# A change to a kernel

A Trainium2 kernel in raw Bass. Each change is traced through the code before it is run; then its result is given, and at the end why.

## The inputs

From the reference program:

~~~python
D_MODEL = 1024
BATCH = 1
SEQ = 512
DEPTH = 2
EPS = 1e-6
RWKV_HEADS = 8
RWKV_HEAD_DIM = 64
RWKV_DIM = RWKV_HEADS * RWKV_HEAD_DIM
DECAY_LORA = 64
AAA_LORA = 64
GATE_LORA = 160
RWKV_IN = 3 * RWKV_DIM + DECAY_LORA + AAA_LORA + GATE_LORA
GN_EPS = 64e-5
MLA_HEADS = 4
MLA_NOPE = 64
MLA_ROPE = 32
MLA_QK = MLA_NOPE + MLA_ROPE
MLA_V = 64
MLA_DIM = MLA_HEADS * MLA_V
Q_LORA = 192
KV_LORA = 128
MLA_IN = Q_LORA + KV_LORA + MLA_ROPE
ROPE_THETA = 10000.0
Q_BLOCK = 128
GMLP_GROUPS = 4
GMLP_GROUP_DIM = 64
GMLP_DIM = GMLP_GROUPS * GMLP_GROUP_DIM
CHUNK = 128
GMLP_IN = 2 * GMLP_DIM
N_IN = RWKV_IN + MLA_IN + GMLP_IN
D_MIX = RWKV_DIM + MLA_DIM + GMLP_DIM
MEM_TOKENS = 256
MEM_HEADS = 4
MEM_HEAD_DIM = 64
MEM_DIM = MEM_HEADS * MEM_HEAD_DIM
N_GROUPS = 4
EXPERTS_PER_GROUP = 8
N_EXPERTS = N_GROUPS * EXPERTS_PER_GROUP
TOP_K = 2
D_EXPERT = 512
MOE_BLOCK = 128
kernel_name = 'hybrid_rwkv7_mla_gmlp_memxattn_hmoe'
~~~

The reference program's inputs, by name, type and shape:

~~~text
x: float32 [1, 512, 1024]
mem: float32 [1, 256, 1024]
positions: int32 [1, 512]
norm_mix_g: float32 [2, 1024]
w_in: float32 [2, 1024, 2688]
shift_mu: float32 [2, 1824]
rwkv_w0: float32 [2, 512]
rwkv_w_up: float32 [2, 64, 512]
rwkv_a0: float32 [2, 512]
rwkv_a_up: float32 [2, 64, 512]
rwkv_g_up: float32 [2, 160, 512]
rwkv_k_k: float32 [2, 512]
rwkv_k_a: float32 [2, 512]
rwkv_r_k: float32 [2, 8, 64]
rwkv_ln_g: float32 [2, 512]
rwkv_ln_b: float32 [2, 512]
mla_q_norm_g: float32 [2, 192]
mla_w_uq: float32 [2, 192, 384]
mla_kv_norm_g: float32 [2, 128]
mla_w_ukv: float32 [2, 128, 512]
mla_q_g: float32 [2, 96]
mla_k_g: float32 [2, 96]
gmlp_v_norm_g: float32 [2, 256]
gmlp_ws: float32 [2, 4, 128, 128]
gmlp_b: float32 [2, 4, 128]
w_out: float32 [2, 1024, 1024]
mem_norm_g: float32 [1024]
mem_w_kv: float32 [1024, 512]
mem_k_g: float32 [64]
norm_mem_g: float32 [2, 1024]
mem_w_q: float32 [2, 1024, 256]
mem_q_g: float32 [2, 64]
mem_w_o: float32 [2, 256, 1024]
norm_ffn_g: float32 [2, 1024]
moe_w_group: float32 [2, 1024, 4]
moe_b_group: float32 [2, 4]
moe_w_expert: float32 [2, 1024, 32]
moe_b_expert: float32 [2, 32]
moe_w1: float32 [2, 32, 1024, 512]
moe_w3: float32 [2, 32, 1024, 512]
moe_w2: float32 [2, 32, 512, 1024]
~~~

## The kernel

This version passes the check below. Parts that the changes do not touch are left out, as marked.

~~~python
import numpy as np
import concourse.bass as bass
from concourse import mybir
from contextlib import ExitStack
F32 = mybir.dt.float32
I32 = mybir.dt.int32
ALU = mybir.AluOpType
ACT = mybir.ActivationFunctionType
AX = mybir.AxisListType.X
P = 128
DEPTH, SEQ, D = 2, 512, 1024
NT = SEQ // P
# ... lines 13 to 15 left out
RH, RN = 8, 64
# ... lines 17 to 51 left out
def build(nc, xT_d, memT_d, pos_d, inv_d, colp_d, memcol_d, w_in_d, lora_d, gup_d, gup2_d, wuq_d, wukv_d, wsT_d,
          gb_d, w_out_d, wkv_d, wm_d, wr_d, br_d, we_d, out_d):
    ctx = ExitStack()
    with ctx:
# ... lines 56 to 81 left out
        B = [ctx.enter_context(nc.psum_tensor(f"bank{i}", [P, 512], F32)) for i in range(8)]
# ... lines 83 to 91 left out
        before = sb("before", [P, P])
# ... lines 93 to 96 left out
        lvl = sb("lvl", [P, 5, 32])
# ... lines 98 to 153 left out
        with nc.Block() as block:
# ... lines 155 to 164 left out
            def _(eng):
# ... lines 166 to 168 left out
                def keep(t, pattern, base, cm, op, other):
                    g(eng.affine_select(out=t, in_=t, compare_op=op, fill=other, base=base, pattern=pattern,
# ... lines 171 to 192 left out
                for L in range(5):
                    b = 2 << L
                    v = wide[:, L, :].rearrange("p (a j) -> p a j", j=b)
                    keep(v, [[-2 * b, 64 // b], [0, b]], 0, 1, ALU.is_ge, 0.0)
                    keep(v, [[2 * b, 64 // b], [0, b]], b, -1, ALU.is_gt, 0.0)
                for R in (slice(0, 64), slice(64, P)):
                    odd = slice(R.start // 2, R.stop // 2)
                    g(eng.tensor_copy(lvl[R, :, :], wide[R, 0:5, odd]))
                    g(eng.tensor_copy(pair[R, :], wide[R, 5, odd]))
                    g(eng.tensor_copy(eye[R, :], ident[R, R]))
# ... lines 203 to 209 left out
                g(eng.iota(slot_iota[:, :], pattern=[[1, SEQ]], base=0, channel_multiplier=0,
                           allow_small_or_imprecise_dtypes=True))
                g(eng.iota(slot0[:, :], pattern=[[CAP, NE]], base=0, channel_multiplier=0,
# ... lines 213 to 218 left out
            def _(eng):
# ... lines 220 to 224 left out
                v(eng.tensor_tensor(ang.rearrange("p (i j) -> p i j", i=NT),
                                    pf.unsqueeze(2).to_broadcast([P, NT, HALF]),
                                    small[:, 0:HALF].unsqueeze(1).to_broadcast([P, NT, HALF]), ALU.mult))
# ... lines 228 to 314 left out
        with nc.Fori(0, DEPTH) as layer:
# ... lines 316 to 341 left out
            def norm_spread(eng, n0):
                eng.wait_ge(s_rr, n0 + 1)
                for i in range(NT):
                    last = nc.tensor.transpose(B[4][:, i * P:(i + 1) * P],
                                               rs4[:, i:i + 1].to_broadcast([P, P]), ident[:, :])
# ... lines 347 to 371 left out
            def head_spread(out, src):
                for e in range(2):
                    last = nc.tensor.matmul(out[RN * e:RN * (e + 1), :], src[:, e:e + 1].to_broadcast([P, RN]),
# ... lines 375 to 415 left out
            with nc.Block() as block:
# ... lines 417 to 432 left out
                def _(eng):
# ... lines 434 to 436 left out
                    for i in range(NT):
                        v = head_give[:, :, :].rearrange("p c (e n) -> p c e n", e=2)
                        g(eng.affine_select(out=v, in_=v, compare_op=ALU.not_equal, fill=1.0, base=-32 * i,
# ... lines 440 to 505 left out
                def _(eng):
# ... lines 507 to 542 left out
                    v(eng.tensor_tensor(chunks(X5), chunks(X5),
                                        small[:, 0:16].unsqueeze(2).to_broadcast([P, 16, P]), ALU.subtract))
# ... lines 545 to 622 left out
                        for k in range(KD):
                            if n == 0:
                                eng.wait_ge(s_h, k + 1)
                            last = nc.tensor.matmul(B[n % 4][0:w, :], ins_units[unit][:, k, u0:u0 + w], hT[:, k, :],
                                                    start=k == 0, stop=k == KD - 1)
                        last.then_inc(s_pj, 1)
                        if n in between:
                            between[n]()
                    eng.wait_ge(s_win[5], 16)
                    for i in range(NT):
                        n = NTILE + i
                        eng.wait_ge(s_pad, n - 3)
                        for k in range(KD):
                            last = nc.tensor.matmul(B[n % 4][:, 0:288], hT[:, k, i * P:(i + 1) * P],
                                                    ins_units[5][:, k, :], start=k == 0, stop=k == KD - 1)
                        last.then_inc(s_pj, 1)
                        if n in between:
                            between[n]()
            big = [ring[:, n, :].rearrange("p (h m t) -> p h m t", h=RH, m=4) for n in range(2)]
            XU = [ring_view(2, 1024 * n, 1024).rearrange("p (h t) -> p h t", h=RH) for n in range(2)]
            XUc = ring_view(2, 2048, 1024).rearrange("p (h t) -> p h t", h=2 * RH)
            XLc = ring_view(2, 3072, 1024).rearrange("p (h t) -> p h t", h=2 * RH)
            h_flat = hT[:, :, :].rearrange("p k t -> p (k t)")
            Vt, Bt, Kt = [[h_flat[:, 512 * (3 * n + q):512 * (3 * n + q) + 512] for n in range(2)] for q in range(3)]
            T1c = ring_view(4, 1280, 512).rearrange("p (h t) -> p h t", h=2 * RH)
            T1j = ring_view(4, 1792, 1024).rearrange("p (h t) -> p h t", h=2 * RH)
            Wm = [ap.rearrange("p (h t) -> p h t", h=RH) for ap in (ring_view(4, 0, 512), h_flat[:, 3584:4096])]
            Um = ring_view(4, 512, 512).rearrange("p (h t) -> p h t", h=RH)
            ST = ring_view(5, 0, 256).rearrange("p (c t) -> p c t", c=RC)
            Stmp = ring_view(4, 1024, 256).rearrange("p (c t) -> p c t", c=RC)
            STb = [ap.rearrange("p (c t) -> p c t", c=RC) for ap in (ring_view(4, 3328, 512), h_flat[:, 3072:3584])]
            s_bz, s_wb, s_kv = sem("state_blocks_zeroed"), sem("tril_ak_v"), sem("state_kv")
            s_wbc = sem("tril_ak_v_copied")
            s_tr, s_tc = sem("chunk_transposed"), sem("chunk_copied")
            s_g4, s_gm = sem("products_done"), sem("products_masked")
            s_a0, s_am = sem("a_products_done"), sem("a_products_kept")
            s_xi, s_xz = sem("inverse_start_by_pool"), sem("inverse_zeroed")
            s_x0, s_xt, s_xc = sem("inverse_start"), sem("inverse_flipped"), sem("inverse_flip_copied")
            s_xd, s_xe = sem("inverse_flipped_by_dve"), sem("inverse_diagonal_copied")
            s_t1, s_tm, s_u1, s_xa = sem("level_a"), sem("level_a_masked"), sem("level_b"), sem("level_added")
            s_w, s_wc, s_u, s_uc = sem("w_done"), sem("w_copied"), sem("u_done"), sem("u_copied")
            s_y, s_yc, s_st, s_stc = sem("y_done"), sem("y_copied"), sem("state_done"), sem("state_kept")
            HALVES = (slice(0, 64), slice(64, P))
            def odd(ap, L):
                return ap.rearrange("p h (a two j) -> p h a two j", two=2, j=2 << L)[:, :, :, 1, :]
            def odd1(ap, L):
                return ap.rearrange("p (a two j) -> p a two j", two=2, j=2 << L)[:, :, 1, :]
            def packed(ap, L):
                return ap.rearrange("p (h a j) -> p h a j", h=4, j=2 << L)
            def packed1(ap, L):
                return ap.rearrange("p (a j) -> p a j", j=2 << L)
            def four(ap):
                return ap.rearrange("p (h t) -> p h t", h=4)
            def quarter(ap, q):
                return ap[:, 4 * q:4 * q + 4, :]
            def start_block(eng, step, s):
                for R in HALVES:
                    step(eng.tensor_tensor(even(XLc[R, RH * s:RH * s + RH, :]), even(big[s][R, :, 0, R]),
                                           pair[R, :].unsqueeze(1).to_broadcast([64, RH, 32]), ALU.mult))
                x = even(XLc[:, RH * s:RH * s + RH, :])
                return eng.tensor_tensor(x, x, even1(eye[:, :]).unsqueeze(1).to_broadcast([P, RH, 32]), ALU.add)
            def even(ap):
                return ap.rearrange("p h (a two) -> p h a two", two=2)[:, :, :, 0]
            def even1(ap):
                return ap.rearrange("p (a two) -> p a two", two=2)[:, :, 0]
            with nc.Block() as block:
                @block.tensor
                def _(eng):
                    def outputs(n):
                        s, tok = n % 2, slice(n * P, (n + 1) * P)
                        for c in range(RC):
                            o = slice(c * P, (c + 1) * P)
                            if n:
                                nc.tensor.matmul(B[6 + s][:, o], STb[s][:, c, :], rT[:, c, tok], start=True,
                                                 stop=False)
                            for m, Z in ((3, fours(Vt[s])), (2, fours(flat(Um)))):
                                for e in range(2):
                                    rows = slice(64 * e, 64 * e + 64)
                                    last = nc.tensor.matmul(B[6 + s][rows, o], Z[:, c, rows],
                                                            big[s][:, 2 * c + e, m, :], start=n == 0 and m == 3,
# ... lines 703 to 709 stand in the diff
                        for s in range(2):
                            n = n0 + s
                            tok = slice(n * P, (n + 1) * P)
                            for c in range(RC):
                                g = RH * n + 2 * c
                                if n0 and s and c == 0:
                                    eng.wait_ge(s_yc, 2)
                                for e in range(2):
                                    rows = slice(64 * e, 64 * e + 64)
                                    last = nc.tensor.matmul(B[6 * s + e][:, c * P:(c + 1) * P], AT[rows, c, tok],
                                                            BT[rows, c, tok], start=True, stop=True)
                                if c == RC - 1:
                                    last.then_inc(s_a0, 1)
                                if g >= 4:
                                    eng.wait_ge(s_gm, g - 2)
                                for m, (lt, rt) in enumerate(((kT, AT), (BT, rT), (kT, rT))):
                                    for e in range(2):
                                        rows = slice(64 * e, 64 * e + 64)
                                        last = nc.tensor.matmul(B[2 + (g + e) % 4][:, m * P:(m + 1) * P],
                                                                lt[rows, c, tok], rt[rows, c, tok], start=True,
                                                                stop=True)
                                last.then_inc(s_g4, 1)
                        eng.wait_ge(s_am, 2 * n0 + 4)
                        for s in range(2):
                            n = n0 + s
                            tok = slice(n * P, (n + 1) * P)
                            for q, src in enumerate((vT, BT, kT)):
                                i = 3 * n + q
                                if i >= 2:
                                    eng.wait_ge(s_tc, i - 1)
                                for c in range(RC):
                                    last = nc.tensor.transpose(B[i % 2][:, c * P:(c + 1) * P], src[:, c, tok],
                                                               ident[:, :])
                                last.then_inc(s_tr, 1)
# ... lines 744 to 772 stand in the diff
                                                           XU[s][0:64, 4 * (q % 2) + i, 0:64], ident[0:64, 0:64])
                            last.then_inc(s_xt, 1)
                            for i in range(4):
                                last = nc.tensor.matmul(B[q][0:64, i * 64:(i + 1) * 64],
                                                        big[s][64:128, 4 * (q % 2) + i, 0, 0:64],
# ... lines 778 to 784 stand in the diff
                                                        T1j[0:64, 4 * q + i, :], start=True, stop=True)
                            last.then_inc(s_u1, 1)
                        if n0 == 0:
                            eng.wait_ge(s_xz, 1)
                        for s in range(2):
                            for h in range(RH):
                                last = nc.tensor.matmul(B[s][:, h * 64:(h + 1) * 64], big[s][:, h, 1, :],
                                                        Vt[s][:, h * 64:(h + 1) * 64], start=True, stop=True)
                            last.then_inc(s_wb, 1)
# ... lines 794 to 800 stand in the diff
                                    last = nc.tensor.matmul(B[4][:, c * P:(c + 1) * P], AT[:, c, tok],
                                                            STb[n % 2][:, c, :], start=True, stop=True)
                                last.then_inc(s_w, 1)
                            if s:
                                outputs(n - 1)
                            if n < NT - 1:
                                for h in range(RH):
                                    rows = slice(64 * (h % 2), 64 * (h % 2) + 64)
                                    hs = slice(h * 64, (h + 1) * 64)
                                    last = nc.tensor.matmul(B[5][rows, (h // 2) * 64:(h // 2) * 64 + 64],
                                                            Kt[s][:, hs], Vt[s][:, hs], start=True, stop=True)
                                last.then_inc(s_kv, 1)
                            if n:
                                eng.wait_ge(s_wc, n)
                            else:
                                eng.wait_ge(s_wbc, 1)
                            for h in range(RH):
                                last = nc.tensor.matmul(B[2][:, h * 64:(h + 1) * 64], XU[s][:, h, :], Wm[s][:, h, :],
                                                        start=True, stop=True)
                            last.then_inc(s_u, 1)
                            eng.wait_ge(s_uc, n + 1)
                            if n < NT - 1:
                                for h in range(RH):
                                    rows = slice(64 * (h % 2), 64 * (h % 2) + 64)
                                    last = nc.tensor.matmul(B[3][rows, (h // 2) * 64:(h // 2) * 64 + 64],
                                                            Bt[s][:, h * 64:(h + 1) * 64], Um[:, h, :], start=True,
                                                            stop=True)
                                last.then_inc(s_st, 1)
                        outputs(n0 + 1)
                @block.gpsimd
                def _(eng):
                    eng.memset(STb[0], 0.0).then_inc(s_bz, 1)
                    eng.memset(STb[1], 0.0).then_inc(s_bz, 1)
# ... lines 834 to 840 stand in the diff
                                              .unsqueeze(1).to_broadcast([64, 2 * RH, 32])))
                        eng.wait_ge(s_am, 2 * n0 + 2)
                        start_block(eng, g, 0).then_inc(s_xi, 1)
                        eng.wait_ge(s_xi, n0 // 2 + 1)
                        if n0 == 0:
                            g(eng.memset(XU[0][64:128, :, 0:64], 0.0))
                            g(eng.memset(XU[1][64:128, :, 0:64], 0.0))
                            eng.sem_inc(s_xz, 1)
                @block.scalar
                def _(eng):
                    for n0 in (0, 2):
                        if n0:
                            eng.wait_ge(s_y, n0)
                        for s in range(2):
                            eng.wait_ge(s_a0, n0 + s + 1)
                            for e in range(2):
                                eng.activation(big[s].rearrange("p (c two) m t -> p two c m t", two=2)[:, e, :, 0, :],
                                               four(B[6 * s + e][:, :]), ACT.Copy).then_inc(s_am, 1)
                        for i in range(3 * n0, 3 * n0 + 6):
                            dst = (Vt, Bt, Kt)[i % 3][(i // 3) % 2]
# ... lines 861 to 867 stand in the diff
                            last.then_inc(s_xe, 1)
                        for q in range(4):
                            eng.wait_ge(s_xt, 2 * n0 + q + 1)
                            eng.activation(quarter(XLc, q)[0:64], four(B[4 + q][0:64, 0:256]),
                                           ACT.Copy).then_inc(s_xc, 1)
                        for s in range(2):
                            eng.wait_ge(s_wb, n0 + s + 1)
                            eng.activation(flat(Wm[s]), B[s][:, :], ACT.Copy).then_inc(s_wbc, 1)
                        for s in range(2):
                            n = n0 + s
                            eng.wait_ge(s_u, n + 1)
                            eng.activation(flat(Um), B[2][:, :], ACT.Copy).then_inc(s_uc, 1)
                            if s:
                                eng.wait_ge(s_y, n)
                                eng.activation(rT[:, :, (n - 1) * P:n * P], fours(B[6][:, :]),
                                               ACT.Copy).then_inc(s_yc, 1)
                        eng.wait_ge(s_y, n0 + 2)
                        eng.activation(rT[:, :, (n0 + 1) * P:(n0 + 2) * P], fours(B[7][:, :]),
                                       ACT.Copy).then_inc(s_yc, 1)
                @block.vector
                def _(eng):
                    v = vch.on(eng)
                    k = 0
                    for n0 in (0, 2):
                        if n0:
                            eng.wait_ge(s_y, n0)
                        def start_flip(s):
                            return eng.transpose(XUc[:, RH * s:RH * s + RH, :].rearrange("p h t -> p (h t)"),
                                                 XLc[:, RH * s:RH * s + RH, :].rearrange("p h t -> p (h t)"))
                        for s in range(2):
                            n = n0 + s
                            for h in range(RH):
                                g = RH * n + h
                                eng.wait_ge(s_g4, g // 2 + 1)
                                eng.tensor_tensor(big[s][:, h, 1:4, :],
                                                  B[2 + g % 4][:, 0:3 * P].rearrange("p (m t) -> p m t", m=3),
                                                  mask4[:, 1:4, :], ALU.mult).then_inc(s_gm, 1)
                                if s and h == 5:
                                    eng.wait_ge(s_xi, n0 // 2 + 1)
                                    start_flip(0).then_inc(s_x0, 1)
# ... lines 908 to 945 stand in the diff
                            n = n0 + s
                            if n:
                                eng.wait_ge(s_w, n)
                                eng.wait_ge(s_wbc, n + 1)
                                eng.tensor_tensor(flat(Wm[s]), B[4][:, :], flat(Wm[s]), ALU.add).then_inc(s_wc, 1)
                            if n == NT - 1:
                                continue
                            eng.wait_ge(s_kv, n + 1)
                            kv, bu = [B[b][:, 0:256].rearrange("p (c t) -> p c t", c=RC) for b in (5, 3)]
                            if n:
                                v(eng.tensor_tensor(Stmp, kv, ST[:, :, :], ALU.add))
                            else:
                                v(eng.tensor_copy(Stmp, kv))
                                eng.wait_ge(s_bz, 2)
                            eng.wait_ge(s_st, n + 1)
                            v(eng.tensor_tensor(Stmp, bu, Stmp, ALU.add))
                            for e in range(2):
                                rows = slice(64 * e, 64 * e + 64)
                                last = eng.tensor_tensor(STb[(n + 1) % 2][rows, :, 64 * e:64 * e + 64], Stmp[rows],
                                                         fexp[rows, :, n:n + 1].to_broadcast([64, RC, RN]), ALU.mult)
                            last.then_inc(s_stc, 1)
                            if n < NT - 2:
                                v(eng.tensor_tensor(ST[:, :, :], Stmp,
                                                    fexp[:, :, n:n + 1].to_broadcast([P, RC, RN]), ALU.mult))
            s_gn1, s_gn2, s_gn3, s_gn4 = sem("gn_mean"), sem("gn_centred"), sem("gn_squared"), sem("gn_var")
            s_gn5, s_gn6, s_gg = sem("gn_root"), sem("gn_factors"), sem("gate_done")
            s_gn7 = sem("gn_factors_spread")
            s_gz = sem("gn_factors_zeroed")
            gn_var, gn_rs = ring_view(1, 0, P), ring_view(1, 512, 512)
            with nc.Block() as block:
                @block.gpsimd
                def _(eng):
                    eng.memset(gn_rs, 0.0).then_inc(s_gz, 1)
                @block.tensor
                def _(eng):
                    for c in range(RC):
                        nc.tensor.matmul(B[c][:, :], head_mean[:, :], rT[:, c, :], start=True,
                                         stop=True).then_inc(s_gn1, 1)
                    eng.wait_ge(s_gn3, RC)
                    heads_summed(B[4], X1).then_inc(s_gn4, 1)
                    def gate(c):
                        nc.tensor.matmul(B[c][:, :], gup_w[:, c * P:(c + 1) * P], gd, start=True, stop=False)
                        nc.tensor.matmul(B[c][:, :], gup2_w[:, c * P:(c + 1) * P], sg2, start=False,
                                         stop=True).then_inc(s_gg, 1)
                    gate(0)
                    eng.wait_ge(s_gn5, 1)
                    for c in range(RC):
                        heads_given(B[4 + c], c, gn_rs).then_inc(s_gn7, 1)
                    for c in range(1, RC):
                        gate(c)
                @block.scalar
                def _(eng):
                    for c in range(RC):
                        eng.wait_ge(s_gn2, c + 1)
                        eng.activation(X1[:, c, :], rT[:, c, :], ACT.Square).then_inc(s_gn3, 1)
                    eng.activation(small[:, 628:629], epsc[:, 0:1], ACT.Sqrt)
                    eng.wait_ge(s_gz, 1)
                    eng.wait_ge(s_gn6, 1)
                    root_by_tile(eng, gn_rs, gn_var).then_inc(s_gn5, 1)
                @block.vector
                def _(eng):
                    v = vch.on(eng)
                    for c in range(RC):
                        eng.wait_ge(s_gn1, c + 1)
                        eng.tensor_tensor(rT[:, c, :], rT[:, c, :], B[c][:, :], ALU.subtract).then_inc(s_gn2, 1)
                    for c in range(RC):
                        if c == 0:
                            eng.wait_ge(s_gn4, 1)
                            v(eng.tensor_scalar(gn_var, B[4][:, 0:P], 1.0 / RN, GN_EPS, ALU.mult, ALU.add))
                            eng.reciprocal(gn_var, gn_var).then_inc(s_gn6, 1)
                        eng.wait_ge(s_gn7, c + 1)
                        v(eng.scalar_tensor_tensor(out=X2[:, c, :], in0=rT[:, c, :], scalar=col("ln_g", c),
                                                   in1=B[4 + c][:, :], op0=ALU.mult, op1=ALU.mult))
                        v(eng.scalar_tensor_tensor(out=X2[:, c, :], in0=X2[:, c, :], scalar=col("ln_b", c),
                                                   in1=bonus[:, c, :], op0=ALU.add, op1=ALU.add))
                        eng.wait_ge(s_gg, c + 1)
                        v(eng.tensor_tensor(hT[:, c, :], X2[:, c, :], B[c][:, :], ALU.mult))
            end_stage()
            q_sb = ring_view(0, 0, 1536).rearrange("p (i h n) -> p i h n", i=NT, h=HEADS)
            k_sb = ring_view(0, 1536, 1536).rearrange("p (i h n) -> p i h n", i=NT, h=HEADS)
# ... lines 1026 to 1093 left out
            with nc.Block() as block:
# ... lines 1095 to 1106 left out
                def _(eng):
# ... lines 1108 to 1114 left out
                    eng.tensor_tensor(wsm, wsm, mask4[:, 2:3, :].to_broadcast([P, 4, P]),
# ... lines 1116 to 1172 left out
                def _(eng):
# ... lines 1174 to 1183 left out
                    cos_b = cosT[:, :, :].unsqueeze(2).to_broadcast([P, NT, HEADS, HALF])
                    sin_b = sinT[:, :, :].unsqueeze(2).to_broadcast([P, NT, HEADS, HALF])
# ... lines 1186 to 1191 left out
                    v(eng.tensor_copy(k_sb[:, :, :, NOPE:QK], kr[:, :, :].unsqueeze(2).to_broadcast(
# ... lines 1193 to 1213 left out
                    for z, t in enumerate((q_sb, k_sb)):
                        f = t.rearrange("p i h n -> p (i h) n")
                        eng.tensor_tensor(f, f, qk_rs[:, 16 * z:16 * z + 16].unsqueeze(2).to_broadcast(
                            [P, 16, QK]), ALU.mult).then_inc(s_qn, 1)
                    f = gv.rearrange("p i (g n) -> p (i g) n", n=RN)
                    eng.tensor_tensor(f, f, g_rs.unsqueeze(2).to_broadcast([P, 16, RN]), ALU.mult).then_inc(s_gn, 1)
# ... lines 1220 to 1231 left out
                    for c in range(2):
                        eng.wait_ge(s_sp, c + 1)
                        v(eng.scalar_tensor_tensor(out=gtmp.rearrange("p (n t) -> p n t", t=P),
                                                   in0=B[6 + c][:, :].rearrange("p (n t) -> p n t", t=P),
                                                   scalar=col("gv_g", c),
                                                   in1=gbb[:, c:c + 1, :].to_broadcast([P, NT, P]),
# ... lines 1238 to 1353 left out
            def norm_x(eng, v, h):
                eng.wait_ge(s_xe, 4 * (h + 1))
                v(eng.reciprocal(smx[:, 4 * h:4 * h + 4], smx[:, 4 * h:4 * h + 4]))
                eng.tensor_tensor(Px[h % 2], Px[h % 2],
                                  smx[:, 4 * h:4 * h + 4].unsqueeze(2).to_broadcast([P, NT, MEM]),
# ... lines 1359 to 1522 left out
            def bc(ap, n):
                return ap.unsqueeze(2).to_broadcast([P, NT, n])
            def row(ap, n):
                return ap.unsqueeze(1).to_broadcast([P, NT, n])
            with nc.Block() as block:
# ... lines 1528 to 1577 left out
                def _(eng):
# ... lines 1579 to 1594 left out
                    v(eng.tensor_tensor(em.rearrange("p i (g n) -> p i g n", g=NG),
                                        lg[:, :, NG:NG + NE].rearrange("p i (g n) -> p i g n", g=NG),
                                        gt.unsqueeze(3).to_broadcast([P, NT, NG, EPG]), ALU.add))
# ... lines 1598 to 1658 left out
            def select(eng, z, ranks):
                return eng.tensor_tensor(selg[z].rearrange("p i (e s) -> p i e s", e=GE),
                                         slot_iota[:, 0:CAP].unsqueeze(1).unsqueeze(1).to_broadcast([P, NT, GE, CAP]),
                                         ranks.rearrange("p e i -> p i e").unsqueeze(3).to_broadcast([P, NT, GE, CAP]),
# ... lines 1663 to 1665 left out
            def xg_out(z, part):
                return xgg[z][:, 2 * part:2 * part + 2, :].rearrange("p k s -> p (k s)")
            with nc.Block() as block:
# ... lines 1669 to 1691 left out
                def _(eng):
                    def gather_part(part):
                        if part >= 2:
                            eng.wait_ge(s_xg, part - 1)
                        for k in (2 * part, 2 * part + 1):
                            last = pe_gather_k(0, k, b_gather[part % 2])
# ... lines 1698 to 1756 left out
                def _(eng):
# ... lines 1758 to 1760 left out
                    for part in range(GE):
                        eng.wait_ge(s_g, part + 1)
                        eng.tensor_copy(xg_out(0, part), b_gather[part % 2][:, :]).then_inc(s_xg, 1)
# ... lines 1764 to 1783 left out
                    v(eng.tensor_tensor(more_t, slot_iota[0:1, 0:MORE].unsqueeze(2).to_broadcast([1, MORE, NE]),
                                        more_cum.unsqueeze(1).to_broadcast([1, MORE, NE]), ALU.is_ge))
# ... lines 1786 to 1788 left out
                    v(eng.tensor_tensor(more_t, more_t, more_x.unsqueeze(1).to_broadcast([1, MORE, NE]), ALU.mult))
# ... lines 1790 to 1819 left out
            with nc.If(n_more > 0):
                with nc.Fori(0, n_more) as j:
                    e = nc.values_load(smalli[0:1, bass.ds(16 + j, 1)], min_val=0, max_val=NE - 1)
                    b = nc.values_load(smalli[0:1, bass.ds(32 + j, 1)], min_val=1, max_val=SEQ // CAP - 1)
                    with nc.Block() as block:
# ... lines 1825 to 1850 left out
                                                 stop=True).then_inc(o_sem["add"], 1)
# ... lines 1852 to 1862 left out
                        def _(eng):
                            eng.tensor_tensor(
                                sel0,
                                slot_iota[:, bass.ds(b * CAP, CAP)].unsqueeze(1).to_broadcast([P, NT, CAP]),
                                rankm[:, bass.ds(e, 1), :].rearrange("p a i -> p (a i)").unsqueeze(2)
                                .to_broadcast([P, NT, CAP]), ALU.is_equal).then_inc(o_sem["sel"], 1)
                            eng.wait_ge(o_sem["sel"], 1)
                            for half in range(2):
                                last = eng.tensor_tensor(
                                    hr[1].rearrange("p (i a s) -> p i a s", i=NT, a=2)[:, :, half, :], sel0,
                                    gates[:, :, bass.ds(e, 1)].to_broadcast([P, NT, CAP]), ALU.mult)
# ... lines 1874 to 1881 left out
                                eng.wait_ge(o_sem["add"], k + 1)
# ... lines 1883 to 1931 left out
def pack(inputs):
    c = np.ascontiguousarray
    L = DEPTH
    def cols(a, n):
        return a.reshape(L, n, P).transpose(0, 2, 1)
# ... lines 1937 to 1939 left out
    mu = np.concatenate([i["shift_mu"], zeros(L, 15 * P - i["shift_mu"].shape[1])], 1)
    qn = i["mla_q_norm_g"]
    cq = np.stack([np.concatenate([zeros(L, 32), qn[:, :96]], 1), np.concatenate([qn[:, 96:], zeros(L, 32)], 1)], 2)
    pad32 = zeros(L, 32)
    colp = np.concatenate([
        cols(i["norm_mix_g"], 8), cols(i["norm_mem_g"], 8), cols(i["norm_ffn_g"], 8), cols(mu, 15),
        cols(i["rwkv_w0"], 4), cols(i["rwkv_a0"], 4), cols(i["rwkv_k_k"], 4), cols(i["rwkv_k_a"], 4),
        cols(i["rwkv_r_k"].reshape(L, 512), 4), cols(i["rwkv_ln_g"], 4), cols(i["rwkv_ln_b"], 4), cq,
# ... lines 1948 to 1953 left out
    wuq = np.stack([np.concatenate([zeros(L, 32, 384), wuq[:, :96]], 1),
                    np.concatenate([wuq[:, 96:], zeros(L, 32, 384)], 1)], 2)
    wr = np.concatenate([i["moe_w_group"], i["moe_w_expert"]], 2).reshape(L, 8, P, NG + NE).transpose(0, 2, 1, 3)
# ... lines 1957 to 1964 left out
    up = np.stack([rows(i[f"moe_w{j}"].reshape(L * NE, D, DE)).reshape(L * NE, P, 2, 2048) for j in (1, 3)], 3)
    down = rows(i["moe_w2"].reshape(L * NE, DE, D))
    we = np.concatenate([up.reshape(L * NE, P, 2, 4096), down[:, :, None]], 2)
# ... lines 1968 to 1995 left out
~~~

## The check

Each version is built for the chip and then run in the instruction-level simulator with its race detector on. The run must end, and the outputs must be finite and agree with the reference within bounds. A version can fail by a data race, a semaphore race, a deadlock, NaN or inf, wrong values, a read of memory that it has not written, or a refusal by the build. The simulator fills memory that was never written with NaN and refuses most reads of bytes that still belong to an earlier tile.

## Change 1, to the kernel above

~~~diff
--- before.py
+++ after.py
@@ -703,7 +703,7 @@
                                                             stop=m == 2)
                         last.then_inc(s_y, 1)
                     for n0 in (0, 2):
-                        flips, turned, levels = 4 * (n0 // 2), 16 * (n0 // 2), 24 * (n0 // 2)
+                        flips, turned, levels = 4 * (n0 // 2), 8 * (n0 // 2), 14 * (n0 // 2)
                         if n0:
                             eng.wait_ge(s_wbc, 2)
                             eng.wait_ge(s_stc, 2)
@@ -744,29 +744,29 @@
                         eng.wait_ge(s_tc, 3 * n0 + 6)
                         eng.wait_ge(s_gm, RH * n0 + 2 * RH)
                         for L in range(5):
-                            for q in range(4):
+                            for s in range(2):
                                 if L:
-                                    eng.wait_ge(s_xa, levels + 4 * (L - 1) + q + 1)
+                                    eng.wait_ge(s_xa, levels + 2 * (L - 1) + s + 1)
                                 else:
-                                    eng.wait_ge(s_x0, n0 + q // 2 + 1)
-                                for i in range(4):
+                                    eng.wait_ge(s_x0, n0 + s + 1)
+                                for i in range(RH):
                                     for R in HALVES:
-                                        last = nc.tensor.matmul(packed1(B[q][R, i * 32:(i + 1) * 32], L),
-                                                                big[q // 2][R, 4 * (q % 2) + i, 0, R],
-                                                                odd1(XUc[R, 4 * q + i, :], L), start=True, stop=True)
+                                        last = nc.tensor.matmul(packed1(B[s][R, i * 32:(i + 1) * 32], L),
+                                                                big[s][R, i, 0, R], odd1(XUc[R, RH * s + i, :], L),
+                                                                start=True, stop=True)
                                 last.then_inc(s_t1, 1)
-                            for q in range(4):
-                                eng.wait_ge(s_tm, levels + 4 * L + q + 1)
+                            for s in range(2):
+                                eng.wait_ge(s_tm, levels + 2 * L + s + 1)
                                 if L:
-                                    eng.wait_ge(s_xd, turned + 4 * (L - 1) + q + 1)
-                                for i in range(4):
+                                    eng.wait_ge(s_xd, turned + 2 * (L - 1) + s + 1)
+                                for i in range(RH):
                                     for R in HALVES:
-                                        last = nc.tensor.matmul(B[4 + q][R, i * 32:(i + 1) * 32], XLc[R, 4 * q + i, :],
-                                                                T1c[R, 4 * q + i, :], start=True, stop=True)
+                                        last = nc.tensor.matmul(B[6 + s][R, i * 32:(i + 1) * 32], XLc[R, RH * s + i, :],
+                                                                T1c[R, RH * s + i, :], start=True, stop=True)
                                 last.then_inc(s_u1, 1)
                         for q in range(4):
                             s = q // 2
-                            eng.wait_ge(s_xa, levels + 16 + q + 1)
+                            eng.wait_ge(s_xa, levels + 8 + s + 1)
                             eng.wait_ge(s_xe, n0 + s + 1)
                             for i in range(4):
                                 last = nc.tensor.transpose(B[4 + q][0:64, i * 64:(i + 1) * 64],
@@ -778,7 +778,7 @@
                                                         XU[s][64:128, 4 * (q % 2) + i, 64:128], start=True, stop=True)
                             last.then_inc(s_t1, 1)
                         for q in range(4):
-                            eng.wait_ge(s_tm, levels + 20 + q + 1)
+                            eng.wait_ge(s_tm, levels + 10 + q + 1)
                             eng.wait_ge(s_xc, flips + q + 1)
                             for i in range(4):
                                 last = nc.tensor.matmul(B[4 + q][0:64, i * 64:(i + 1) * 64], XLc[0:64, 4 * q + i, :],
@@ -794,7 +794,7 @@
                         for s in range(2):
                             n = n0 + s
                             tok = slice(n * P, (n + 1) * P)
-                            eng.wait_ge(s_xa, levels + 20 + 2 * (s + 1))
+                            eng.wait_ge(s_xa, levels + 10 + 2 * (s + 1))
                             if n:
                                 eng.wait_ge(s_stc, n)
                                 for c in range(RC):
@@ -834,7 +834,7 @@
                     g = gch.on(eng)
                     for n0 in (0, 2):
                         if n0:
-                            eng.wait_ge(s_xa, 24)
+                            eng.wait_ge(s_xa, 14)
                         for R in HALVES:
                             g(eng.tensor_copy(XLc[R, :, :].rearrange("p h (a two) -> p h a two", two=2)[:, :, :, 1],
                                               eye[R, :].rearrange("p (a two) -> p a two", two=2)[:, :, 1]
@@ -861,7 +861,7 @@
                             eng.wait_ge(s_tr, i + 1)
                             eng.activation(dst, B[i % 2][:, :], ACT.Copy).then_inc(s_tc, 1)
                         for s in range(2):
-                            eng.wait_ge(s_xa, 24 * (n0 // 2) + 12 + 2 * (s + 1))
+                            eng.wait_ge(s_xa, 14 * (n0 // 2) + 6 + (s + 1))
                             for R in HALVES:
                                 last = eng.activation(XU[s][R, :, R.start:R.start + 32],
                                                       XUc[R, RH * s:RH * s + RH, 0:32], ACT.Copy)
@@ -908,38 +908,41 @@
                         eng.wait_ge(s_am, 2 * n0 + 4)
                         v(start_block(eng, v, 1))
                         start_flip(1).then_inc(s_x0, 1)
-                        def turn_blocks(q):
-                            eng.wait_ge(s_xa, k - 3 + q)
-                            eng.transpose(quarter(XLc, q).rearrange("p h t -> p (h t)"),
-                                          quarter(XUc, q).rearrange("p h t -> p (h t)")).then_inc(s_xd, 1)
+                        def part(ap, s):
+                            return ap[:, RH * s:RH * s + RH, :]
+                        def turn_blocks(s):
+                            eng.wait_ge(s_xa, k - 1 + s)
+                            eng.transpose(part(XLc, s).rearrange("p h t -> p (h t)"),
+                                          part(XUc, s).rearrange("p h t -> p (h t)")).then_inc(s_xd, 1)
                         for L in range(5):
-                            for q in range(4):
+                            for s in range(2):
                                 k += 1
                                 eng.wait_ge(s_t1, k)
-                                eng.tensor_tensor(quarter(T1c, q), four(B[q][:, 0:P]),
-                                                  lvl[:, L, :].unsqueeze(1).to_broadcast([P, 4, 32]),
+                                eng.tensor_tensor(part(T1c, s), B[s][:, 0:256].rearrange("p (h t) -> p h t", h=RH),
+                                                  lvl[:, L, :].unsqueeze(1).to_broadcast([P, RH, 32]),
                                                   ALU.mult).then_inc(s_tm, 1)
-                            for q in range(4):
-                                eng.wait_ge(s_u1, k - 3 + q)
+                            for s in range(2):
+                                eng.wait_ge(s_u1, k - 1 + s)
                                 if L < 4:
-                                    x = odd(quarter(XUc, q), L)
-                                    eng.tensor_tensor(x, packed(B[4 + q][:, 0:P], L), x, ALU.add).then_inc(s_xa, 1)
-                                    if q:
-                                        turn_blocks(q - 1)
+                                    x = odd(part(XUc, s), L)
+                                    eng.tensor_tensor(x, B[6 + s][:, 0:256].rearrange("p (h a j) -> p h a j", h=RH,
+                                                                                     j=2 << L),
+                                                      x, ALU.add).then_inc(s_xa, 1)
+                                    turn_blocks(s)
                                     continue
                                 for R in HALVES:
                                     last = eng.tensor_tensor(
-                                        XU[q // 2][R, 4 * (q % 2):4 * (q % 2) + 4, R.start + 32:R.stop],
-                                        four(B[4 + q][R, 0:P]), quarter(XUc, q)[R, :, 32:64], ALU.add)
+                                        XU[s][R, :, R.start + 32:R.stop],
+                                        B[6 + s][R, 0:256].rearrange("p (h t) -> p h t", h=RH),
+                                        part(XUc, s)[R, :, 32:64], ALU.add)
                                 last.then_inc(s_xa, 1)
-                            if L < 4:
-                                turn_blocks(3)
+                        base = k
                         for q in range(4):
                             k += 1
                             eng.wait_ge(s_t1, k)
                             eng.tensor_copy(quarter(T1j, q)[0:64], four(B[q][0:64, 0:256])).then_inc(s_tm, 1)
                         for q in range(4):
-                            eng.wait_ge(s_u1, k - 3 + q)
+                            eng.wait_ge(s_u1, base + q + 1)
                             eng.tensor_copy(XU[q // 2][0:64, 4 * (q % 2):4 * (q % 2) + 4, 64:128],
                                             four(B[4 + q][0:64, 0:256])).then_inc(s_xa, 1)
                         for s in range(2):
~~~

### Trace

1. Hunks in order.
- PE constants: `turned` becomes 8 and `levels` 14 per pass of n0; `flips` stays 4.
- PE level loop: four quarters become two halves s. T1 goes to `B[s]` cols 0:256, U to `B[6 + s]`. Waits touch s_xa, s_x0, s_tm, s_xd; the joining stage's s_xa wait becomes `levels + 8 + s + 1`.
- PE joining stage: s_tm wait `levels + 10 + q + 1`.
- PE w/u stage: s_xa wait `levels + 10 + 2 * (s + 1)`.
- Pool: s_xa wait 14 for n0=2.
- ScalarE: s_xa wait `14 * (n0 // 2) + 6 + (s + 1)` before copying XUc into XU.
- VectorE: `part`, `turn_blocks(s)`, mask, add and level-4 writes by halves; `base = k`; final s_u1 wait `base + q + 1`.

2. Totals per n0. PE increments s_t1 at 5×2 levels plus 4 quarters = 14, and s_u1 the same. VectorE increments s_tm 10+4 = 14. s_xa rises by 2 in each of L=0..3 (8), by 2 at L=4 (10), and by 4 in the final copies (14). s_xd rises by 2 for L=0..3 = 8. So 14 and 8 match `levels` and `turned`. s_xt and s_xc remain 4 per pass, so `flips` still fits; s_x0 and s_xe remain 2, so `n0 + s + 1` fits.

3. VectorE's k. At n0=0, L=0: k is 2 after the mask loop. `wait_ge(s_u1, k - 1 + s)` asks 1, then 2, and `turn_blocks` asks s_xa 1, then 2, after the add that gives exactly that value. At L=3, k=8: 7, 8. At L=4, k=10: 9, 10. Then base=10; s_t1 is awaited at 11..14 and s_u1 at 11..14. At n0=2, L=0, k=16: 15, 16, against 14 counted before. Every one is right, and the closure reads k at call time, after both increments.

4. PE waits. L=1, s=0: s_xa 1; s=1: 2. L=4: 7, 8. s_tm at L=0: 1, 2; L=4: 9, 10; join: 11..14. s_xd for L=1: 1, 2; L=4: 7, 8. At n0=2, L=1: s_xd 9, 10, following 8. All agree with the increments.

5. Could the new order deadlock? VectorE per level: mask s0, mask s1, add s0, turn s0, add s1, turn s1. PE: T s0, T s1, U s0, U s1, next level T s0. U s0 of level L needs mask s0 and turn s0 of L-1, both earlier in VectorE's stream. Next T s0 needs add s0 only. `turn_blocks` waits for the add just in front of it on the same queue, whose completion increments s_xa without further help. The cycle stays open.

6. Does VectorE read its own add too soon? The Trainium skill's VectorE page says that a same-engine read after write needs a semaphore. The wait on s_xa k-1+s inside `turn_blocks(s)` is that semaphore, so dropping the one-quarter delay costs time only.

7. XLc and XUc hazards. Turn s writes XLc half s, which U s of the same level read; VectorE passed `wait_ge(s_u1, ...)` for that half first. The add of L+1 writes XUc half s, which the turn of L read; that add awaits U of L+1, which awaited s_xd of L. T of level L read XUc before T1c was masked, before U, before the add. T1c is rewritten at L+1 only after VectorE awaited both s_u1 of L. No unordered pair remains.

8. PSUM banks on entry. B[0], B[1] held the transposes; `wait_ge(s_tc, 3 * n0 + 6)` covers ScalarE's reads. B[6], B[7] held A products; PE's `wait_ge(s_am, 2 * n0 + 4)` covers those, and at n0=2 `wait_ge(s_yc, 2)` covers the output reads. B[2]..B[5] are covered by s_gm at RH*n0+16.

9. Banks between levels. T of L+1 rewrites B[s] after PE awaited s_tm of L for both halves. U of L+1 rewrites B[6+s] after T of L+1 awaited s_xa of L for that half. While VectorE reads B[7], PE may write B[0]: another bank. The collision rule by bank × quadrant holds. The width is 8×32 = 256 fp32, inside one 2 KiB bank. All matmuls are start and stop together, so clearing has_written bits harms no partial sum. R=0:64 and 64:128 write different quadrants.

10. Entry to the joining stage. q=0,1 await s_xa 9 and write B[4], B[5] by transpose and B[0], B[1] by matmul. Neither of the former is used by the levels now, and B[0], B[1] were last read by masks already awaited at 9 and 10. q=2,3 await s_xa 10 and write B[6], B[7], whose last reads were the L=4 adds, and B[2], B[3], free since s_gm. Is VectorE possibly still reading B[7] when q=0 starts? Yes, but q=0 does not touch it.

11. ScalarE writes `quarter(XLc, q)[0:64]` after s_xt. For q=0,1 only half 0 is overwritten; PE had s_xa 9, hence s_u1 of U half 0. For q=2,3 it had 10. The last turn, L=3, finished under s_xd 7, 8 before those U products. Those writes are ordered too.

12. ScalarE's early copy of XUc cols 0:32. Level 3 completes half s at s_xa 6+s+1 = 7, 8; at n0=2 it is 21, 22. Level 4 writes only XU cols R.start+32:R.stop, reading XUc 32:64, so the copied columns are final. The ScalarE destination is R.start:R.start+32, disjoint from VectorE's. PE joins on both s_xe and s_xa.

13. Shapes. At L=0, `odd(part(XUc, s), 0)` is [128, 8, 16, 2] and the PSUM view with j=2 is [128, 8, 16, 2]; at L=3, [128, 8, 2, 16] both. Three free dims, as in an s3s3d3 layout. Mask: [128, 8, 32] on all three operands. L=4: XU[s][R, :, 32 cols], PSUM [64, 8, 32], XUc [64, 8, 32]. One PSUM input each, no two SBUF inputs. The transpose is [128, 512], the shape that `start_flip` uses.

14. Names. `part` is defined within the n0 loop before use and takes (ap, s); `quarter`, `four`, `odd`, `packed1` exist. `packed` merely falls idle. In PE the level's s is reassigned by `s = q // 2`.

15. Later readers. PE's u stage awaits s_xa 12 for s=0, 14 for s=1: two final copies each, matching q // 2. Pool's 14 at n0=2 follows s_u1 14, so PE no longer reads XLc. Wb writes B[0], B[1] after s_tm 11..14, when the T1j copies have read them.

16. Weighing: every counter, bank and shape agrees with its counterpart. The riskiest new access is the immediate turn of XLc half s, closed by `eng.wait_ge(s_xa, k - 1 + s)` behind the s_u1 wait. The lines left out hold no printed use of these counters within this block. The forecast is a pass.

Verdict before the run: it passes the check (chance of passing: 93 in 100).

### Result

The version passed the check. It also gave the right result on a Trainium2 chip.

## Why change 1 passed

A near version failed with a data race:

~~~text
PsumBankConflict: PSUM bank conflict (core 0): PE WRITE(bank5) and the earlier DVE READ(bank5) both use PSUM bank 5, partitions 0-31, and nothing orders them: the earlier instruction is DVE instruction #163 and engine PE is only synchronized with DVE instructions through #162.
Prior Instruction I-2553 : DVE TensorTensor wait:S[level_b]>=10 out=[dt.float32@ring_set+9248:[[24576, 64], [128, 8], [1, 32]]] in=[dt.float32@bank5_set:[[512, 64], [1, 256]], dt.float32@ring_set+10784:[[24576, 64], [64, 8], [1, 32]]] op=AluOpType.add 
[cut]
~~~

From that version to this one:

~~~diff
--- before.py
+++ after.py
@@ -762,5 +762,5 @@
                                 for i in range(RH):
                                     for R in HALVES:
-                                        last = nc.tensor.matmul(B[4 + s][R, i * 32:(i + 1) * 32], XLc[R, RH * s + i, :],
+                                        last = nc.tensor.matmul(B[6 + s][R, i * 32:(i + 1) * 32], XLc[R, RH * s + i, :],
                                                                 T1c[R, RH * s + i, :], start=True, stop=True)
                                 last.then_inc(s_u1, 1)
@@ -926,5 +926,5 @@
                                 if L < 4:
                                     x = odd(part(XUc, s), L)
-                                    eng.tensor_tensor(x, B[4 + s][:, 0:256].rearrange("p (h a j) -> p h a j", h=RH,
+                                    eng.tensor_tensor(x, B[6 + s][:, 0:256].rearrange("p (h a j) -> p h a j", h=RH,
                                                                                      j=2 << L),
                                                       x, ALU.add).then_inc(s_xa, 1)
@@ -934,5 +934,5 @@
                                     last = eng.tensor_tensor(
                                         XU[s][R, :, R.start + 32:R.stop],
-                                        B[4 + s][R, 0:256].rearrange("p (h t) -> p h t", h=RH),
+                                        B[6 + s][R, 0:256].rearrange("p (h t) -> p h t", h=RH),
                                         part(XUc, s)[R, :, 32:64], ALU.add)
                                 last.then_inc(s_xa, 1)
~~~

The fragile place is the entry to the joining stage. For q=0 and q=1, s is 0, so `eng.wait_ge(s_xa, levels + 8 + s + 1)` asks 9 at n0=0. That proves only that half 0's level-4 adds are done. VectorE may still be adding half 1. PE meanwhile writes `B[4 + q]`, banks 4 and 5, and `B[q]`, banks 0 and 1.

What keeps this right is that U now lives in `B[6 + s]`, so half 1's add reads bank 7. Banks 6 and 7 are written by q=2 and q=3, which ask 10, after both halves.

With `B[4 + s]`, half 1 was in bank 5, which q=1 also writes. The message fits: DVE #163 waits for level_b>=10, reads bank5 at 256 columns and adds to XU, while PE is synchronized only through #162. That is half 1's add of rows 0:64; #162 is likely half 0's last add, which gives 9. The part of the message printed does not name the writer, but between the waits for 9 and for 10 PE's only writes of bank 5 are q=1's transposes.

The kernel before the change also used `B[4 + q]`, but each quarter awaited its own add, `levels + 16 + q + 1`. The rule is in the message, and the Trainium skill's PSUM page likewise forbids two engines in one bank and quadrant at once.

The trace in hindsight. The forecast was right. Step 10 decided it: it set the wait of 9 for q=0 and q=1 beside a VectorE still reading B[7], and found B[4], B[5], B[0] and B[1] free. Step 9 covered the banks between levels. Step 16 named the immediate turn of XLc as the riskiest access, while the near version broke at the bank sharing of step 10. The pass, on simulator and chip, bears out the recounted totals of 14 for s_xa and 8 for s_xd; no step's finding rested on a left-out line.

To carry over. When a pipeline is regrouped from quarters into halves while a later stage stays in quarters, list for each later quarter which half its wait proves finished, and check that the PSUM banks it writes hold nothing the other half's engine may still read.
